# A two-block sequence mixer with adaptive normalisation, recurrence, attention and gated branches

A Trainium2 kernel in Tile, and a series of changes to it. Each change is traced through the code, then its result is given.

The kernel normalises a 512 by 1024 input, scales and shifts it per channel with a modulation computed from `c`, and runs two blocks of projections, recurrent, attention, convolution and gated branches before a final norm. Weights stream in the order of `plan()` through raw buffers and are split into a high and a low part, so that most products are three matmul passes into one of eight PSUM banks. Working tiles come from numbered slots: `get` takes the front of a queue, `put` appends to its end, and each slot tag has one buffer. During startup the Vector and Scalar engines follow the code's order under `manual_schedule`; later, generator coroutines in `sides` are stepped between matmul items. Tracked reads and writes of each tile supply the waits between engines.

## The inputs

The reference program's inputs, by name, type and shape:

~~~text
x: float32 [1, 512, 1024]
c: float32 [1, 1024]
norm_pre_w: float32 [1, 1024]
ada_w: float32 [1, 1024, 3072]
ada_b: float32 [1, 3072]
w_in: float32 [1, 1024, 6144]
pool_w: float32 [1, 4, 256, 256]
pool_scale: float32 [1, 1024]
hgrn_lower_bounds: float32 [1, 1024]
hgrn_norm_w: float32 [1, 128]
w_out: float32 [1, 2048, 1024]
norm_post_w: float32 [1, 1024]
norm_g_2: float32 [1, 1024]
w_in_2: float32 [1, 1024, 11208]
gm_ln_g_2: float32 [1, 512]
gm_ln_b_2: float32 [1, 512]
gm_w_s_2: float32 [1, 4, 128, 128]
gm_b_s_2: float32 [1, 4, 128]
dsa_kv_g_2: float32 [1, 128]
dsa_w_uk_2: float32 [1, 4, 128, 128]
dsa_w_uv_2: float32 [1, 4, 128, 128]
conv_w_2: float32 [1, 3, 512]
fox_b_f_2: float32 [1, 4]
w_branch_2: float32 [1, 4, 512, 1024]
w_out_2: float32 [1, 1024, 1024]
final_g_2: float32 [1024]
~~~

## The kernel

This version passes the check below. Parts that the changes do not touch are left out, as marked.

~~~python
from collections import deque
from contextlib import ExitStack
import numpy as np
import concourse.bass as bass
import concourse.tile as tile
from concourse import mybir
from concourse._compat import with_exitstack
F32 = mybir.dt.float32
F32R = mybir.dt.float32r
I32 = mybir.dt.int32
AF = mybir.ActivationFunctionType
ALU = mybir.AluOpType
AX = mybir.AxisListType
S = 512
NT = S // 128
EPS = 1e-6
HSCALE = 128 ** -0.5
NEG = -1e30
MARK = -3e38
RAW_W = 2048
RAWB = 3
WB = 3
LA = 2
NSLOT = 54
NSPAN = 2
R1 = 1.5
R2 = 1.6
ORD = "u4 u5 gp4 u6 gp5 u7 gp6 gp7 pw1 g6 g7"
GP = 6
GS = 3
DM = 1
C_U, C_GP, C_Q, C_F, C_I, C_GH = 0, 1024, 2048, 3072, 4096, 5120
(P_AU, P_AV, P_AZ, P_BQ, P_BC, P_BQI, P_BKI, P_BWI, P_BZ, P_CB, P_CC, P_CX, P_CZ,
 P_DQ, P_DK, P_DV, P_DF, P_DZ, P_G) = (
    0, 512, 1024, 1536, 2048, 2176, 2432, 2496, 2500, 3012, 3524, 4036, 4548,
    5060, 5572, 6084, 6596, 6600, 7112)
BRANCHES = (0, 2, 3, 1)
PRODUCTS = ((1, "11"), (5, "11"), (6, "11"), (3, "22"), (7, "12"), (2, "21"), (4, "11"))
MID = ("ki qi0 qi1 au0 az0 au1 az1 au2 az2 au3 az3 dv dq0 dk0 bc bq0 dq1 dk1 dz0 bq1 dq2 dk2 bq2 dq3 dk3 bq3 "
       "cc0 cx0 dz1 cb0 cz0 dz2 bz0 dz3 cc1 cx1 cb1 cz1 bz1 cc2 cx2 cb2 cz2 bz2 cc3 cx3 cb3 cz3 bz3").split()
def plan():
    def half(n, hf):
        return [f"wb{n}_{hf}_{j}" for j in range(2)]
    raws = []
    for j in range(4):
        raws.append([(f"s{2 * j}", 896), (f"s{2 * j + 1}", 896)])
    g = ["q3"] + [f"i0_{j}" for j in range(4)] + [f"g{i}" for i in range(4)]
    g += ["u0", "u1", "u2", "u3", "gp0", "gp1", "gp2", "gp3", "pw0"]
    g += [f"f{i}" for i in range(4, 8)] + [f"q{i}" for i in range(4, 8)]
    g += [f"i1_{j}" for j in range(4)] + ["g4", "g5"]
    g += ORD.split()
    g += [f"wp{h}_{j}" for h in range(2) for j in range(4)]
    g += [f"wh{h}_{j}" for j in range(4) for h in range(2)]
    g += [f"av_{j}" for j in range(4)]
    for nm in MID:
        g += [f"dv_{j}" for j in range(4)] if nm == "dv" else [nm]
    pairs = [g[i:i + 2] for i in range(0, len(g), 2)]
    for n in BRANCHES:
        pairs += [[f"B{n}_11"], [f"B{n}_12"], [f"B{n}_22"], half(n, 1), [f"B{n}_21"], half(n, 0)]
    pairs += [["w20_0", "w20_1"], ["w21_0", "w21_1"], ["w20_2", "w21_2"], ["w20_3", "w21_3"]]
    tail = [[(n, 2048 if n[0] == "B" else 1024) for n in p] for p in pairs]
    for i, (m, s) in enumerate(((0, "a"), (0, "b"), (1, "a"), (1, "b"))):
        tail.insert(GP + GS * i, [(f"adg{m}{s}", 2048)])
    return raws + tail
# ... lines 65 to 79 left out
):
    nc = tc.nc
    V, A, G, T = nc.vector, nc.scalar, nc.gpsimd, nc.tensor
    const = ctx.enter_context(tc.tile_pool(name="const", bufs=1))
    psum = ctx.enter_context(tc.tile_pool(name="psum", bufs=1, space=bass.MemoryType.PSUM))
    def act(o, i, func, **kw):
        return A.activation(o, i, func, **kw)
    class Slot:
        def __init__(self, i):
            self.i = i
            if i < NSLOT:
                t = const.tile([128, 512], F32, name=f"slot{i}", tag=f"slot{i}")[:]
            else:
                i -= NSLOT
                t = const.tile([128, 768], F32, name=f"span{i}", tag=f"span{i}")[:, 0:512]
# ... lines 95 to 98 left out
    def get():
        assert free_slots, "out of slots"
        s = Slot(free_slots.popleft())
        low[0] = min(low[0], len(free_slots))
        return s
    def put(*ss):
        for s in ss:
            free_slots.append(s.i)
    banks = deque(psum.tile([128, 512], F32, name=f"bank{i}") for i in range(8))
    def bget():
        assert banks, "out of banks"
        return banks.popleft()
    def bput(*bs):
        for b in bs:
            banks.append(b)
    spans = deque(const.tile([128, 768], F32, name=f"span{i}", tag=f"span{i}") for i in range(NSPAN))
    ratios = [const.tile([128, 128], F32, name=f"ratio{i}") for i in range(2)]
    v_i = [0]
    PV = const.tile([128, pv.shape[1]], F32, name="PV")
    CST = const.tile([128, 576], F32, name="CST")
    MSK = const.tile([128, msk.shape[1]], I32, name="MSK")
    ONES = const.tile([128, 128], F32R, name="ONES")
    dram = ctx.enter_context(tc.tile_pool(name="dram", bufs=1, space=bass.MemoryType.DRAM))
    CUM = dram.tile([4, 512], F32, name="CUM")
    SCANM = const.tile([128, 512], F32, name="SCANM")
    IDENT = CST[:, 0:128]
    BOT = CST[:, 128:256]
    CAUS = CST[:, 256:384]
    TRILT = CST[:, 384:512]
    CORR = CST[:, 512:576]
    SM = const.tile([128, 64], F32, name="SM")
    mv = const.tile([128, 8], F32, name="mv")
    LNRS = const.tile([128, 4], F32, name="lnrs")
    st6 = const.tile([128, NT, 6], F32, name="bnst")
    wi = const.tile([128, NT, 4], F32, name="wi")
    best = const.tile([128, 8], F32, name="best")
    cq = const.tile([128, NT, 4], F32, name="cq")
    EPST = const.tile([128, 1], F32, name="EPST")
    NST = 24
    ST = [const.tile([128, 8], F32, name=f"small{i}") for i in range(NST)]
    st_i = [0]
    def small(n):
        t = ST[st_i[0] % NST]
        st_i[0] += 1
        return t[:, 0:n]
    raws = plan()
    raw_t = [const.tile([128, RAW_W], F32, name=f"raw{i}") for i in range(RAWB)]
    whi = [const.tile([128, 1024], F32R, name=f"whi{i}") for i in range(WB)]
    wlo = [const.tile([128, 1024], F32R, name=f"wlo{i}") for i in range(WB)]
    HH = const.tile([128, 8, 512], F32R, name="HH")
    HL = const.tile([128, 8, 512], F32R, name="HL")
# ... lines 150 to 178 left out
        def __init__(self, tile_=None):
            self.t = tile_
            self.s = None if tile_ is not None else [get() for _ in range(4)]
        def at(self, o, w):
            if self.t is not None:
                return self.t[:, o:o + w]
            assert o % 512 == 0 and w == 512
            return self.s[o // 512].f
    pool = deque(Buf(t) for t in raw_t)
    raw_b = {}
    def width(w, *bufs):
        return w if all(b.t is not None for b in bufs) else 512
# ... lines 191 to 203 left out
    def add_buf():
        pool.append(Buf())
        dma_raw()
# ... lines 207 to 230 left out
    def pump(upto):
        while ws["split"] <= min(upto, len(flat) - 1):
            i = ws["split"]
            name, r, o, w = flat[i]
            if i in in_slots:
                hs, ls = [get(), get()], [get(), get()]
                for kk in range(2):
                    src = raw_b[r].at(o + kk * 512, 512)
                    with tc.high_priority():
                        A.activation(hs[kk].r, src, AF.Copy)
                        V.tensor_sub(ls[kk].r, src, hs[kk].r)
                in_slots[i] = hs, ls
                used(r)
                ws["split"] += 1
                continue
            if i not in split_ids:
                if i >= ws["next"]:
                    return
                ws["split"] += 1
                continue
            while ws["prep"] <= i + 1:
                prep(ws["prep"])
                ws["prep"] += 1
            s = split_ids[i] % WB
            b = raw_b[r]
            with tc.high_priority():
                n = width(w, b)
                for c in range(0, w, n):
                    A.activation(whi[s][:, c:c + n], b.at(o + c, n), AF.Copy)
                    V.tensor_sub(wlo[s][:, c:c + n], b.at(o + c, n), whi[s][:, c:c + n])
            used(r)
            ws["split"] += 1
    def wget(name, ahead=LA):
        i = ws["next"]
        assert flat[i][0] == name, (flat[i][0], name)
        ws["next"] += 1
        pump(i + ahead)
        if i in in_slots:
            return in_slots[i]
        s = split_ids[i] % WB
        return whi[s], wlo[s]
    def adaget(name):
        i = ws["next"]
        assert flat[i][0] == name, (flat[i][0], name)
        ws["next"] += 1
        return flat[i][1]
    def mm(o, l, r, start, stop, **kw):
        T.matmul(o, l, r, start=start, stop=stop, **kw)
    def mm3(o, lh, ll, rh, rl, start, stop):
        mm(o, lh, rh, start, False)
        mm(o, lh, rl, False, False)
        mm(o, ll, rh, False, stop)
    def proj(name, b):
        h, l = wget(name)
        for k in range(8):
            c = slice(k * 128, (k + 1) * 128)
            mm3(b[:], h[:, c], l[:, c], HH[:, k, :], HL[:, k, :], k == 0, k == 7)
    def rsqrt(y, v):
        n = v.shape[1]
        t = small(n)
        V.tensor_scalar(t.bitcast(I32), v.bitcast(I32), 1, None, op0=ALU.logical_shift_right)
        V.tensor_scalar(y.bitcast(I32), t.bitcast(I32), -1, 0x5F3759DF, op0=ALU.mult, op1=ALU.add)
        for _ in range(3):
            V.scalar_tensor_tensor(t, y, -0.5, y, op0=ALU.mult, op1=ALU.mult)
            V.tensor_mul(t, t, v)
            V.scalar_tensor_tensor(y, t, 1.5, y, op0=ALU.add, op1=ALU.mult)
    def split(dst_h, dst_l, src):
        act(dst_h, src, AF.Copy)
        V.tensor_sub(dst_l, src, dst_h)
    def split_slot(s):
        h, l = get(), get()
        split(h.r, l.r, s.f)
        put(s)
        return h, l
    def presplit(tiles, ks):
        for k in ks:
            if isinstance(tiles.get(k), Slot):
                tiles[k] = split_slot(tiles[k])
    def spread(b, w, hl):
        h, l = hl
        mm(b[:], w, h.r, True, False)
        mm(b[:], w, l.r, False, True)
        put(h, l)
    def bc(row, n=512):
        return bass.AP(tensor=rows.tensor, offset=rows.offset + row * 512, ap=[[0, 128], [1, n]])
    def load_x():
# ... lines 317 to 325 left out
    A.dma_start(CST[:, 0:128], cst[:, 0:128])
    A.dma_start(PV, pv)
    x0 = load_x()
    G.memset(EPST, EPS)
    EPSC = EPST[:, 0:1]
    one = get()
    G.memset(one.f[:, 0:128], 1.0)
    G.memset(SCANM, 1.0)
    G.memset(SCANM[:, ::64], 0.0)
    ada = []
    def load_ada(k):
        ada.append([get() for _ in range(4)])
        for i in range(4):
            nc.sync.dma_start(ada[k][i].f, adw[k, :, i * 512:(i + 1) * 512])
    for k in range(7):
        load_ada(k)
        if k % 2 == 0 and k // 2 < RAWB:
            dma_raw()
    nc.sync.dma_start(CST[:, 128:], cst[:, 128:576])
    nc.sync.dma_start(MSK, msk)
    (PV_NPW, PV_AB, PV_PS, PV_LB, PV_HN, PV_KVG, PV_CW, PV_C, PV_BF) = (
        0, 8, 24, 32, 40, 41, 42, 54, 62)
    SC_C = SM[:, 0:8]
    B1 = SM[:, 8:16]
    S1 = SM[:, 16:24]
    SH = SM[:, 24:32]
    LBC = SM[:, 32:40]
    OML = SM[:, 40:48]
    startup = ExitStack()
    startup.enter_context(tc.manual_schedule(engines={mybir.EngineType.DVE, mybir.EngineType.Activation}))
    sq = [get(), get()]
    xb = [bget() for _ in range(8)]
    cb = [get(), get()]
    ss = small(8)
    for h in range(2):
        r = slice(32 * h, 32 * h + 1)
        act(crow.f[r], crow.f[r], AF.Silu)
    act(SC_C, PV[:, PV_C:PV_C + 8], AF.Silu)
    V.tensor_copy(ONES, one.f[:, 0:128])
    warm = small(1)
    act(warm, EPSC, AF.Sqrt)
    for h in range(2):
        r = slice(32 * h, 32 * h + 1)
        mm(xb[6 + h][:], one.f[r, 0:128], crow.f[r, :], True, True)
    put(one, crow)
    rx = small(4)
    def rstd_x(t2, between):
        v, u = small(2), small(2)
        r = rx[:, t2]
        V.tensor_add(v, ss[:, t2], ss[:, 4 + t2.start:4 + t2.stop])
        act(r, v, AF.Sqrt, scale=1.0 / 1024, bias=EPSC)
        if t2.start == 0:
            act(cb[1].f, xb[7][:], AF.Copy)
        between()
        V.tensor_scalar(v, v, 1.0 / 1024, EPS, op0=ALU.mult, op1=ALU.add)
        V.reciprocal(r, r)
        V.scalar_tensor_tensor(u, r, -0.5, r, op0=ALU.mult, op1=ALU.mult)
        V.tensor_mul(u, u, v)
        V.scalar_tensor_tensor(r, u, 1.5, r, op0=ALU.add, op1=ALU.mult)
    def scale_x(t, h):
        if t == 3:
            act(x0[t][h].f, x0[t][h].f, AF.Copy, scale=rx[:, t:t + 1])
        else:
            V.tensor_scalar(x0[t][h].f, x0[t][h].f, rx[:, t:t + 1], None, op0=ALU.mult)
    junk = [get(), get()]
    mds = {}
    def ttr(k, i):
        if i == 0:
            mds[k] = small(4)
        V.tensor_tensor_reduce(junk[i % 2].f, ada[k][i].f, cb[i % 2].f, 1.0, 0.0, ALU.mult, ALU.add,
                               mds[k][:, i:i + 1])
        put(ada[k][i])
    for t in range(NT):
        act(sq[0].f, x0[t][0].f, AF.Square, accum_out=ss[:, t:t + 1])
        if t != 2:
            V.tensor_tensor_reduce(sq[1].f, x0[t][1].f, x0[t][1].f, 1.0, 0.0, ALU.mult, ALU.add, ss[:, 4 + t:5 + t])
        else:
            act(sq[0].f, x0[t][1].f, AF.Square, accum_out=ss[:, 4 + t:5 + t])
        if t == 0:
            V.tensor_copy(cb[0].f, xb[6][:])
        if t == 1:
            rstd_x(slice(0, 2), lambda: None)
            for h in range(2):
                scale_x(0, h)
    scale_x(1, 0)
    rstd_x(slice(2, 4), lambda: scale_x(1, 1))
    V.tensor_scalar(B1, PV[:, PV_AB + 8:PV_AB + 16], 1.0, None, op0=ALU.add)
    for t in range(2, NT):
        for h in range(2):
            scale_x(t, h)
    put(*sq)
    md0 = xb[7][:, 510:512]
    for t in range(NT):
        for k in range(8):
            T.transpose(xb[k][:, t * 128:(t + 1) * 128], x0[t][k // 4].f[:, k % 4 * 128:(k % 4 + 1) * 128], IDENT)
        put(*x0[t])
        if t == 1:
            for i in range(16):
                mm(md0[:, i // 8:i // 8 + 1], ada[0][i // 4].f[:, i % 4 * 128:(i % 4 + 1) * 128],
                   SC_C[:, i % 8:i % 8 + 1], i % 8 == 0, i % 8 == 7)
            put(*ada[0])
            V.tensor_add(SH[:, 0:1], md0[:, 0:1], PV[:, PV_AB:PV_AB + 1])
            V.tensor_scalar(S1[:, 0:1], md0[:, 1:2], B1[:, 0:1], PV[:, PV_NPW:PV_NPW + 1], op0=ALU.add, op1=ALU.mult)
    xnT = [get() for _ in range(8)]
    for k in range(8):
        kc = slice(k, k + 1)
        if k:
            for i in range(1, 4):
                ttr(k, i)
            md = mds[k]
            V.tensor_add(md[:, 0:2], md[:, 0::2], md[:, 1::2])
            V.tensor_add(SH[:, kc], md[:, 0:1], PV[:, PV_AB + k:PV_AB + k + 1])
            V.tensor_scalar(S1[:, kc], md[:, 1:2], B1[:, kc], PV[:, PV_NPW + k:PV_NPW + k + 1],
                            op0=ALU.add, op1=ALU.mult)
        else:
            V.tensor_copy(xnT[1].f, xb[1][:])
        pump(k)
        xk = xnT[k].f if k else xb[0][:]
        act(HH[:, k, :], xk, AF.Identity, scale=S1[:, kc], bias=SH[:, kc])
        if k == 0:
            act(xnT[2].f, xb[2][:], AF.Copy)
        act(xnT[k].f, xk, AF.Identity, scale=S1[:, kc], bias=SH[:, kc])
        if k == 0:
            for i in (3, 4, 5, 6, 7):
                if i in (3, 5):
                    V.tensor_copy(xnT[i].f, xb[i][:])
                else:
                    act(xnT[i].f, xb[i][:], AF.Copy)
            bput(*(xb[i] for i in (1, 2, 3, 0, 4, 5, 6, 7)))
            sacc = [bget() for _ in range(7)]
        if k < 7:
            ttr(k + 1, 0)
        G.tensor_sub(HL[:, k, :], xnT[k].f, HH[:, k, :])
        if k == 1:
            load_ada(7)
        put(xnT[k])
        wh, wl = wget(f"s{k}", 0)
        passes = ((wh, HH, True, False), (wl, HH, False, False), (wh, HL, False, True))
        if k == 0:
            order = [(0, passes[0]), (1, passes[0]), (0, passes[1]), (1, passes[1])]
            order += [(o, p) for o in range(2, 7) for p in passes[0:2]] + [(o, passes[2]) for o in range(7)]
        else:
            order = [(o, p) for p in passes for o in range(7)]
        for o, (w_, h_, first, last) in order:
            mm(sacc[o][:], w_[:, o * 128:(o + 1) * 128], h_[:, k, :], first and k == 0, last and k == 7)
    lbt, lbr = small(8), small(8)
    V.tensor_sub(lbt, PV[:, PV_LB:PV_LB + 8], PV[:, PV_LB:PV_LB + 8])
    act(lbt, lbt, AF.Exp)
    V.reciprocal(lbr, lbt)
    V.tensor_mul(lbt, lbt, lbr)
    V.tensor_sub(LBC, lbt, lbt)
    V.tensor_scalar(OML, LBC, -1.0, 1.0, op0=ALU.mult, op1=ALU.add)
    startup.close()
    def acc_cols(acc, srcs, kk0, total):
        w = srcs[0].shape[1]
        for i, src in enumerate(srcs):
            kk = kk0 + i
            c = SC_C[:, kk:kk + 1]
            if kk == 0:
                V.tensor_scalar(acc[:, 0:w], src, c, None, op0=ALU.mult)
            else:
                V.scalar_tensor_tensor(acc[:, 0:w], src, c, acc[:, 0:w], op0=ALU.mult, op1=ALU.add)
    put(*junk, *cb)
    facc, qacc = sacc[0:4], sacc[4:7]
    lf, kt, qt, vt, gt = {}, {}, {}, {}, {}
    mixH, mixP = {}, {}
    def f_evac(h, b):
        s, k = get(), get()
        act(s.f, b[:], AF.Sigmoid)
        act(k.f, b[:], AF.Sigmoid, scale=-1.0)
        bput(b)
        G.tensor_scalar(k.f, k.f, OML[:, h:h + 1], None, op0=ALU.mult)
        lf[h], kt[h] = s, k
    def f_log(h):
        s = lf[h]
        act(s.f, s.f, AF.Ln, scale=OML[:, h:h + 1], bias=LBC[:, h:h + 1])
    def q_evac(h, b):
        q = get()
        act(q.f, b[:], AF.Copy)
        bput(b)
        qt[h] = q
# ... lines 507 to 512 left out
    def halves(ap, hf):
        v = ap.rearrange("p (b t) -> p b t", t=2 * hf)
        return v[:, :, 0:hf], v[:, :, hf:2 * hf]
# ... lines 516 to 534 left out
    def chunk_mm(bank, l, r):
        for c in range(NT):
            cs = slice(c * 128, (c + 1) * 128)
            mm(bank[:, cs], l.f[:, cs], r.f[:, cs], True, True)
    def quarters(hf, b, q, k):
        kd, v = get(), spans.popleft()
# ... lines 541 to 563 left out
    def quarters_mm(bs, kd, v):
        for c in range(NT):
            mm(bs[c // 2][:, c % 2 * 192:(c % 2 + 1) * 192], kd.f[:, c * 128:(c + 1) * 128],
               v[:, c * 192:(c + 1) * 192], True, True)
        put(kd)
        spans.append(v)
# ... lines 570 to 582 left out
    def half_mm(bank, l, r):
        for c in range(NT):
            mm(bank[0:64, c * 64:(c + 1) * 64], l(c), r(c), True, True)
    def half_merge(at, bank, hf):
        a3 = at.f.rearrange("p (c t) -> p c t", t=128)
# ... lines 588 to 591 left out
    def hgrn(h):
# ... lines 593 to 598 left out
        act(e.f[:, 256:512], lo_, AF.Exp, scale=-0.5)
        V.tensor_tensor_scan(b.f, SCANM, l.f, 0.0, op0=ALU.mult, op1=ALU.add)
        def par(s, i):
            return s.f.rearrange("p (b t) -> p b t", t=2)[:, :, i]
# ... lines 603 to 705 left out
    sides = []
    waiting = deque()
    def start_sides(limit):
        while waiting and len(sides) < limit and waiting[0][0]():
            sides.append(waiting.popleft()[1]())
    def step(g):
        try:
            next(g)
        except StopIteration:
            sides.remove(g)
    def step_sides(limit):
        start_sides(limit)
        for g in list(sides):
            step(g)
    credit = [0.0]
    def run(items, limit=2, rate=None, every=1):
        for i, (fetch, mmf, ev) in enumerate(items):
# ... lines 723 to 725 left out
            else:
                start_sides(limit)
                credit[0] += R1 if len(waiting) + len(sides) > 4 else R2
                while credit[0] >= 1.0 and sides:
                    credit[0] -= 1.0
# ... lines 731 to 742 left out
        def mmf():
            hold["b"] = bget()
            proj(name, hold["b"])
# ... lines 746 to 763 left out
            def ev():
                for t in range(NT):
                    evac(t, hold["b"][t])
                    bput(hold["b"][t])
            items.append((None, mmf, ev if j == 3 else None))
        return items
    def i_evac(g):
        def ev(t, b):
            s = get()
            act(s.f, b[:], AF.Copy)
            vt.setdefault(g, []).append(s)
        return ev
# ... lines 776 to 866 left out
    def both(first, item):
        def mmf():
            first()
            item[1]()
        return (item[0], mmf, item[2])
    def gate_load(m, part):
        def load():
            r = flat[names.index(f"adg{m}{part}")][1]
            gadw[m, part] = [get() for _ in range(4)]
            for i, t in enumerate(gadw[m, part]):
                nc.sync.dma_start(t.f, wts[r, :, i * 512:(i + 1) * 512])
# ... lines 878 to 901 left out
    GN = []
    XT = {}
    names = [f[0] for f in flat]
    start = names.index("q3")
    for h in range(8):
        waiting.append((lambda h=h: h in qt and h in lf and h // 4 in vt and len(vt[h // 4]) == 4 and h in gt
                        if False else (h in qt and h in lf and len(vt.get(h // 4, ())) == 4),
                        lambda h=h: hgrn(h)))
# ... lines 910 to 941 left out
        def ev():
            for t in range(NT):
                XT[t, h] = get()
                act(XT[t, h].f, wp_banks[h][t][:], AF.Copy)
                bput(wp_banks[h][t])
# ... lines 947 to 979 left out
    run(build_items(), rate=1)
    while sides or waiting:
        step_sides(2)
    free_slots.extend(range(NSLOT, NSLOT + NSPAN))
    def load_row(r):
        row = [get(), get()]
        for h in range(2):
            nc.sync.dma_start(row[h].f, bc(r + h))
        return row
    ROW = load_row(4)
# ... lines 990 to 1034 left out
    def scale_row(row):
        for h in range(2):
            act(row[h].f, row[h].f, AF.Copy, scale=-0.5)
    more = []
    def rstd(src, to, row, parts=None):
        ss2, v, r, u = small(3), small(1), small(1), small(1)
        j = get()
        if parts:
            act(j.f, src[0].f, AF.Square, accum_out=ss2[:, 0:1])
            V.tensor_mul(to[0].f, src[0].f, row[0].f)
            for p, b in enumerate(parts):
                c = slice(256 * p, 256 * p + 256)
                V.tensor_add(src[1].f[:, c], src[1].f[:, c], b[:, 0:256])
                act(j.f[:, c], src[1].f[:, c], AF.Square, accum_out=ss2[:, 1 + p:2 + p])
                V.tensor_mul(to[1].f[:, c], src[1].f[:, c], row[1].f[:, c])
                if p == 0:
                    V.tensor_add(ss2[:, 0:1], ss2[:, 0:1], ss2[:, 1:2])
        else:
            for h in range(2):
                act(j.f, src[h].f, AF.Square, accum_out=ss2[:, h:h + 1])
            V.tensor_mul(to[0].f, src[0].f, row[0].f)
        put(j)
        V.tensor_add(v, ss2[:, 0:1], ss2[:, 2:3] if parts else ss2[:, 1:2])
        act(r, v, AF.Sqrt, scale=1.0 / 1024, bias=EPSC)
        if not parts:
            V.tensor_mul(to[1].f, src[1].f, row[1].f)
        V.tensor_scalar(v, v, 1.0 / 1024, EPS, op0=ALU.mult, op1=ALU.add)
        V.reciprocal(r, r)
        V.scalar_tensor_tensor(u, r, v, r, op0=ALU.mult, op1=ALU.mult)
        V.scalar_tensor_tensor(r, u, -3.0, r, op0=ALU.add, op1=ALU.mult)
        return r
    def after1(t, bk):
# ... lines 1067 to 1076 left out
        act(xs[t][1].f, xs[t][1].f, AF.Copy, scale=r)
    def XT_of(t):
        return [XT[t, 0], XT[t, 1]]
    def norm_T(t):
# ... lines 1081 to 1125 left out
    XD = dram.tile([512, 1024], F32, name="XD")
    def x_block(t, h):
        return XD[t * 128:(t + 1) * 128, h * 512:(h + 1) * 512]
# ... lines 1129 to 1133 left out
    D = {}
# ... lines 1135 to 1145 left out
        def ev(b):
            s = get()
            act(s.f, b[:], AF.Silu)
            bput(b)
            D[key] = s
# ... lines 1151 to 1260 left out
    def attn(ready, pre, logits, soft, val, val3, done):
# ... lines 1262 to 1265 left out
        for i in range(len(units) + 2):
# ... lines 1267 to 1318 left out
            yield
    def dsa():
        wu, wv = get(), get()
        nc.sync.dma_start(wu.f, wukT)
# ... lines 1323 to 1367 left out
        def pre(h):
            q3[h] = get(), get()
            split(q3[h][0].r, q3[h][1].r, ql[h].f)
# ... lines 1371 to 1386 left out
        def val(h, kk):
            return ctok.f[:, kk * 128:(kk + 1) * 128]
        def val3(h, kk):
            return [s_.r[:, kk * 128:(kk + 1) * 128] for s_ in ct3]
        def done(h, ob):
# ... lines 1392 to 1404 left out
            yb[1, h] = s
        yield from attn(lambda h: h in ql, pre, logits, soft, val, val3, done)
        put(wvh, wvl, c, *c3, ctok, *ct3, *bias_slots)
    def fox():
        kt_ = D["ki"]
        r = slice(96, 100)
        y, e, a = get(), get(), get()
        V.tensor_scalar(y.f[r], kt_.f[r], PV[r, PV_BF:PV_BF + 1], None, op0=ALU.add)
        act(e.f[r], y.f[r], AF.Abs)
        act(e.f[r], e.f[r], AF.Exp, scale=-1.0)
        V.tensor_scalar(y.f[r], y.f[r], 0.0, None, op0=ALU.min)
        V.tensor_scalar(a.f[r], e.f[r], 1.0, None, op0=ALU.add)
        yield
        V.scalar_tensor_tensor(e.f[r], a.f[r], -1.0, e.f[r], op0=ALU.add, op1=ALU.subtract)
        act(a.f[r], a.f[r], AF.Ln)
        V.tensor_sub(y.f[r], y.f[r], a.f[r])
# ... lines 1421 to 1423 left out
        cu = kt_
        V.tensor_tensor_scan(cu.f[r], on.f[r], y.f[r], 0.0, op0=ALU.mult, op1=ALU.add)
        put(y, e, a, on)
        yield
        tb = bget()
        for t in range(NT):
            cs = slice(t * 128, (t + 1) * 128)
            T.transpose(tb[:, cs], cu.f[:, cs], IDENT)
        act(cq[:], tb[:].rearrange("p (j f) -> p j f", f=128)[:, :, 96:100], AF.Copy)
        bput(tb)
# ... lines 1434 to 1436 left out
        def load_cum(h):
            if h < 4 and h not in ck:
                ck[h] = get()
                nc.sync.dma_start(ck[h].f, CUM[h:h + 1, :].to_broadcast([128, 512]))
# ... lines 1441 to 1444 left out
        def pre(h):
            load_cum(h)
            for key, to in (("dq", q3), ("dk", k3)):
                to[h] = get(), get()
                split(to[h][0].r, to[h][1].r, D[key, h].f)
        def logits(h, j, b):
            n = 128 * (j + 1)
            if j == 0:
                mm(b[:, 0:n], D["dq", h].f[:, 0:128], D["dk", h].f[:, 0:n], True, True)
                put(D["dq", h], D["dk", h])
            else:
                js = slice(j * 128, (j + 1) * 128)
                mm3(b[:, 0:n], q3[h][0].r[:, js], q3[h][1].r[:, js], k3[h][0].r[:, 0:n], k3[h][1].r[:, 0:n],
                    True, True)
        def soft(h, j, b, p):
            n = 128 * (j + 1)
            mx = small(1)
            V.scalar_tensor_tensor(p.f[:, 0:n], b[:, 0:n], cq[:, j, h:h + 1], ck[h].f[:, 0:n],
                                   op0=ALU.add, op1=ALU.subtract)
            ds_ = slice(j * 128, (j + 1) * 128)
            V.tensor_add(p.f[:, ds_], p.f[:, ds_], CAUS)
# ... lines 1466 to 1469 left out
        def val(h, kk):
            return D["dv", kk].f[:, h * 128:(h + 1) * 128]
        def val3(h, kk):
            return [s_.r[:, h * 128:(h + 1) * 128] for s_ in D["dv3", kk]]
        def done(h, ob):
# ... lines 1475 to 1479 left out
            yb[3, h] = z
        yield from attn(lambda h: ("dk", h) in D, pre, logits, soft, val, val3, done)
        put(D["dv", 1], D["dv", 3], *D["dv3", 0], *D["dv3", 1], *D["dv3", 2])
        D["fox"] = True
    def conv_items(i):
        hold = {}
        def cx_evac(b):
# ... lines 1487 to 1490 left out
            def cw(j):
                return PV[:, PV_CW + 4 * j + i:PV_CW + 4 * j + i + 1]
            V.tensor_scalar(t.f, y.f, cw(2), None, op0=ALU.mult)
            V.scalar_tensor_tensor(t.f[:, 1:512], y.f[:, 0:511], cw(1), t.f[:, 1:512], op0=ALU.mult, op1=ALU.add)
            V.scalar_tensor_tensor(t.f[:, 2:512], y.f[:, 0:510], cw(0), t.f[:, 2:512], op0=ALU.mult, op1=ALU.add)
            put(y)
            hold["t"] = t
        def cb_evac(b):
            t = hold["t"]
            V.tensor_mul(t.f, t.f, b[:])
            bput(b)
        def cz_evac(b):
            t = hold["t"]
            z = get()
            act(z.f, b[:], AF.Silu)
            bput(b)
            V.tensor_mul(t.f, t.f, z.f)
            put(z)
            yb[2, i] = t
        return [b_item(f"cc{i}", copy_evac(("cc", i))), b_item(f"cx{i}", cx_evac),
                b_item(f"cb{i}", cb_evac), b_item(f"cz{i}", cz_evac)]
    def dv_evac(t, b):
        if t < 3:
            D["dv3", t] = get(), get()
            split(D["dv3", t][0].r, D["dv3", t][1].r, b[:])
        if t % 2:
            D["dv", t] = get()
            act(D["dv", t].f, b[:], AF.Copy)
    waiting.append((lambda: True, gmlp))
    waiting.append((lambda: "ki" in D and ("qi", 3) in D, topk))
    waiting.append((lambda: True, fox))
    waiting.append((lambda: ("bq", 0) in D, dsa))
    sg = {}
    mg = {}
    merged = {}
    def A_(hl, i, j):
        return hl[:, 4 * j:4 * j + 4, 256 * i:256 * i + 256]
    sums = {}
    def pair(s, q):
        return s[q].f.rearrange("p (k t) -> p k t", t=256)
    def sums_work():
        def room(n):
            while len(free_slots) < n:
                yield
        def qv(hl, i, j, q):
            return A_(hl, i, j)[:, 2 * q:2 * q + 2, :]
        def split_sum(name, s):
            sums[name] = tuple(zip(*[split_slot(x) for x in s]))
        s1, s2, s3, s4 = [], [], [], []
        for q in range(2):
            yield from room(6)
            s1.append(get())
            d = pair(s1, q)
# ... lines 1544 to 1554 left out
        yield from room(6)
        split_sum("S1", s1)
        yield
        for q in range(2):
# ... lines 1559 to 1582 left out
        put(*s4)
        sums["S4"] = True
        while raw_more[0]:
            yield from room(10)
# ... lines 1587 to 1590 left out
    def presplit_yb(n):
        presplit(yb, [(n, k) for k in range(4)])
# ... lines 1593 to 1629 left out
    def merged_T(hf, ks):
        bs = [bget() for _ in ks]
        for b, k in zip(bs, ks):
            for t in range(NT):
                T.transpose(b[:, t * 128:(t + 1) * 128], mg[t, hf].f[:, k * 128:(k + 1) * 128], IDENT)
        for b, k in zip(bs, ks):
            h, l = get(), get()
# ... lines 1637 to 1642 left out
    def strassen_gate(n):
        X, Y, Z = [], [], []
        p1, p5, u2 = [], [], []
        last = n == BRANCHES[-1]
        def need(name):
            while name not in sums:
                assert sides
                step_sides(4)
        def stat(p, k, ts_):
# ... lines 1652 to 1654 left out
            if p == 3:
                return A_(HH, 1, 0)[:, k, ts_], A_(HL, 1, 0)[:, k, ts_]
            hs, ls = sums[{5: "S1", 6: "S2", 7: "S3"}[p]]
            return tuple(pair(x, k // 2).bitcast(F32R)[:, k % 2, ts_] for x in (hs, ls))
        def copies(to, banks_):
            for t in range(2):
                s = get()
                act(s.f, banks_[t][:], AF.Copy)
                to.append(s)
# ... lines 1664 to 1675 left out
        def product(p):
            to = {1: X, 6: X, 7: X, 4: X, 5: Z, 3: Z, 2: Y}[p]
            opens = p in (1, 5, 2)
            def item(j):
                def mmf():
                    if p in (5, 6, 7, 3):
                        need({5: "S1", 6: "S2", 7: "S3", 3: "S4"}[p])
                    if j == 0 and opens:
                        to.extend(bget() for _ in range(2))
                    h, l = wget(f"P{p}n{n}_{j}")
                    for kk in range(2):
                        k = 2 * j + kk
                        c = slice(kk * 512, (kk + 1) * 512)
                        for t in range(2):
                            ah, al = stat(p, k, slice(t * 128, (t + 1) * 128))
                            go = {} if opens else {"skip_group_check": True}
                            mm(to[t][:], ah, h[:, c], opens and k == 0, False, **go)
                            mm(to[t][:], ah, l[:, c], False, False, **go)
                            mm(to[t][:], al, h[:, c], False, k == 3, **go)
                def ev():
                    if p == 1:
                        copies(p1, X)
                        presplit_yb(n)
                    elif p == 5:
                        copies(p5, Z)
                    elif p == 6:
                        copies(u2, X)
                    elif p == 3:
                        out(0, 1, u2, Z, True)
                    elif p == 7:
                        out(1, 1, p5, X, False)
                    elif p == 2:
                        out(0, 0, p1, Y, True)
                    else:
                        out(1, 0, None, X, True)
                    if last and p in (5, 6, 7):
                        for x in sums[{5: "S1", 6: "S2", 7: "S3"}[p]]:
                            put(*x)
                return (None, mmf, ev if j == 1 else None)
# ... lines 1715 to 1720 left out
        if last:
            a4 = [a4[0], (None, lambda: merged_T(1, (0, 1)), None), a4[1], (None, lambda: merged_T(1, (2, 3)), None)]
        return r + a4 + wb_items(n, 0)
    conv = [conv_items(i) for i in range(4)]
    items = []
    for nm in MID:
        if nm == "dv":
            items += a_items("dv", dv_evac)
        elif nm in ("ki", "bc"):
            items.append(b_item(nm, copy_evac(nm)))
        else:
# ... lines 1732 to 1738 left out
            else:
                items.append(b_item(nm, copy_evac((pre, i), HSCALE if pre == "dq" else None)))
    waiting.append((lambda: "fox" in D, sums_work))
    run(items, limit=4)
    D["mid"] = True
    items = []
    for n in BRANCHES:
        items += strassen_gate(n)
    run(items, limit=4, every=2)
    while sides:
        step_sides(4)
    assert not waiting
    put(D.pop("ki"))
    ROW = load_row(6)
    for t in range(NT):
        for h in range(2):
            XT[t, h] = get()
            nc.sync.dma_start(XT[t, h].f, x_block(t, h))
    scale_row(ROW)
    def after2(t, bk):
        z = [get(), get()]
        for h in range(2):
            V.tensor_add(XT[t, h].f, XT[t, h].f, bk[h][:])
        bput(*bk)
        r = rstd(XT_of(t), z, ROW, more)
        bput(*more)
        put(*XT_of(t))
        for h in range(2):
            if h:
                act(z[h].f, z[h].f, AF.Copy, scale=r)
            else:
                V.tensor_scalar(z[h].f, z[h].f, r, None, op0=ALU.mult)
            eng = A if h else nc.sync
            eng.dma_start(out[t * 128:(t + 1) * 128, h * 512:(h + 1) * 512], z[h].f)
            put(z[h])
    wout_final("w2", merged, after2, (4, 5, 6, 7, 0, 1, 2, 3), ((0, 0), (1, 0), (0, 1), (1, 1)),
               lambda: merged_T(0, (0, 1, 2, 3)))
def _pack(inp):
    def cols(w, idx):
        return w[:, idx]
    def B(w):
        return w.reshape(8, 128, 128).transpose(1, 0, 2).reshape(128, 1024)
    def Ak(w, j, c0, width=512):
        return w[j * 256:(j + 1) * 256, c0:c0 + width].reshape(2, 128, width).transpose(1, 0, 2).reshape(128, 2 * width)
    w1 = inp["w_in"][0]
    w2 = inp["w_in_2"][0]
    ada = inp["ada_w"][0]
    wo = inp["w_out"][0]
    wo2 = inp["w_out_2"][0]
# ... lines 1788 to 1792 left out
    def b1(c):
        return lambda i: B(w1[:, c + i * 128:c + (i + 1) * 128])
    def b2(c):
        return lambda i: B(w2[:, c + i * 128:c + (i + 1) * 128])
    one = {"u": b1(C_U), "gp": b1(C_GP), "q": b1(C_Q), "f": b1(C_F), "g": b1(C_GH),
           "qi": b2(P_BQI), "bq": b2(P_BQ), "dq": b2(P_DQ), "dk": b2(P_DK), "au": b2(P_AU),
           "az": b2(P_AZ), "cc": b2(P_CC), "cx": b2(P_CX), "cb": b2(P_CB), "cz": b2(P_CZ),
           "dz": b2(P_DZ), "bz": b2(P_BZ)}
    def item(name):
        if name.startswith("adg"):
            m, s = int(name[3]), "ab".index(name[4])
            a = ada[s * 512:(s + 1) * 512, 2048 + m * 512:2048 + (m + 1) * 512]
            return a.reshape(4, 128, 512).transpose(1, 0, 2).reshape(128, 2048)
        if name[0] == "s":
            k = int(name[1])
            r = slice(k * 128, (k + 1) * 128)
            return np.concatenate([w1[r, C_F:C_F + 512], w1[r, C_Q:C_Q + 384]], axis=1)
        if name.startswith("pw"):
            p = int(name[2])
            return pw[2 * p:2 * p + 2].reshape(2, 2, 128, 256).transpose(2, 0, 1, 3).reshape(128, 1024)
        if name.startswith("wp") or name.startswith("wh"):
            h, j = int(name[2]), int(name[4])
            return Ak(wo[0:1024] if name[1] == "p" else wo[1024:2048], j, h * 512)
        if name.startswith("w2"):
            return Ak(wo2, (int(name[4]) + 2) % 4, int(name[2]) * 512)
        if name.startswith("wb"):
            n, hf, j = int(name[2]), int(name[4]), int(name[6])
            return Ak(wb[n], j, hf * 512)
        if name[0] == "B":
            n, i, j = int(name[1]), int(name[3]) - 1, int(name[4]) - 1
            a = w2[i * 512:(i + 1) * 512, P_G + n * 1024 + j * 512:P_G + n * 1024 + (j + 1) * 512]
            return a.reshape(4, 128, 512).transpose(1, 0, 2).reshape(128, 2048)
        if name.startswith("av_"):
            return Ak(w2, int(name[3]), P_AV)
        if name.startswith("dv_"):
            return Ak(w2, int(name[3]), P_DV)
        if name[0] == "i":
            return Ak(w1, int(name[3]), C_I + int(name[1]) * 512)
        if name == "ki":
            return B(kiw)
        if name == "bc":
            return B(w2[:, P_BC:P_BC + 128])
        pre = name.rstrip("0123456789")
        return one[pre](int(name[len(pre):]))
    raws = plan()
    wts = np.zeros((len(raws), 128, RAW_W), np.float32)
    for r, items in enumerate(raws):
        o = 0
        for name, w in items:
            wts[r, :, o:o + w] = item(name)
            o += w
    ad = ada[:, 0:2048].reshape(1024, 2, 8, 128).transpose(2, 3, 1, 0).reshape(8, 128, 2048).copy()
    ad[0] = ada[:, 0:2048].reshape(8, 128, 2, 8, 128)[:, :, :, 0].transpose(1, 2, 0, 3).reshape(128, 2048)
    def col(v):
        return v.reshape(-1, 128).T
    bf = np.zeros((128, 1), np.float32)
    bf[96:100, 0] = inp["fox_b_f_2"][0]
    ab = inp["ada_b"][0]
    pv = np.concatenate([
        col(inp["norm_pre_w"][0]), col(ab[0:2048]), col(inp["pool_scale"][0]),
        col(inp["hgrn_lower_bounds"][0]), col(inp["hgrn_norm_w"][0]), col(inp["dsa_kv_g_2"][0]),
        col(inp["conv_w_2"][0].reshape(-1)), col(inp["c"][0]), bf], axis=1)
    rows = np.concatenate([
        inp["norm_post_w"][0], ab[2048:3072], inp["norm_g_2"][0], inp["final_g_2"],
        inp["gm_ln_g_2"][0], inp["gm_ln_b_2"][0], inp["gm_b_s_2"][0].reshape(-1), inp["c"][0]])
    wsT = inp["gm_w_s_2"][0].transpose(2, 0, 1).reshape(128, 512)
    wukT = inp["dsa_w_uk_2"][0].transpose(2, 0, 1).reshape(128, 512)
    wuv = inp["dsa_w_uv_2"][0].transpose(1, 0, 2).reshape(128, 512)
    return wts, ad, pv, rows, wsT, wukT, wuv
def _constants():
    i = np.arange(128)
    s, t = i[:, None], i[None, :]
    ident = (s == t).astype(np.float32)
    bot = ((s == t) | ((t % 2 == 1) & (s == t - 1))).astype(np.float32)
# ... lines 1867 to 1875 left out
def kernel(**inputs):
# ... lines 1877 to 1885 left out
    for name, a in named:
        a = np.ascontiguousarray(a)
        arrays[f"in_{name}_dram"] = a
        args.append(nc.dram_tensor(f"in_{name}_dram", a.shape, mybir.dt.from_np(a.dtype), kind="ExternalInput").ap())
    args.append(nc.dram_tensor("out_0_dram", (S, 1024), F32, kind="ExternalOutput").ap())
    with tile.TileContext(nc) as tc:
        kernel_body(tc, *args)
    r = _run(nc, [arrays], core_ids=[0])
    return np.asarray(r.results[0]["out_0_dram"]).reshape(1, S, 1024)
~~~

## The check

Each version is built for the chip and then run in the instruction-level simulator with its race detector on. The run must end, and the outputs must be finite and agree with the reference within bounds. A version can fail by a data race (a PSUM bank conflict among them), a semaphore race, a deadlock, NaN or inf, wrong values, a read of memory that it has not written, or a refusal by the build. The simulator fills memory that was never written with NaN and refuses most reads of bytes that still belong to an earlier tile. Tile gives a tile its slot at its first write; tiles of one tag take their slots in the order in which the code first writes them, while other ready work may be reordered; a deadlock over slots is found when the kernel is built.

## Change 1, to the kernel above

~~~diff
--- before.py
+++ after.py
@@ -462,8 +462,7 @@
         wh, wl = wget(f"s{k}", 0)
         passes = ((wh, HH, True, False), (wl, HH, False, False), (wh, HL, False, True))
         if k == 0:
-            order = [(0, passes[0]), (1, passes[0]), (0, passes[1]), (1, passes[1])]
-            order += [(o, p) for o in range(2, 7) for p in passes[0:2]] + [(o, passes[2]) for o in range(7)]
+            order = [(o, p) for o in range(7) for p in passes[0:2]] + [(o, passes[2]) for o in range(7)]
         else:
             order = [(o, p) for p in passes for o in range(7)]
         for o, (w_, h_, first, last) in order:
@@ -475,6 +474,7 @@
     V.tensor_mul(lbt, lbt, lbr)
     V.tensor_sub(LBC, lbt, lbt)
     V.tensor_scalar(OML, LBC, -1.0, 1.0, op0=ALU.mult, op1=ALU.add)
+    act(SC_C, PV[:, PV_C:PV_C + 8], AF.Silu)
     startup.close()
     def acc_cols(acc, srcs, kk0, total):
         w = srcs[0].shape[1]
~~~

The change makes the first startup block issue both leading passes of `sacc[0]` before those of `sacc[1]`, and adds a second Silu of the `PV_C` columns into `SC_C` before `startup.close()`. Two things are to be checked: whether each `sacc` bank still receives its `start` matmul first and every pass once, and whether the second write of `SC_C` leaves every reader the same value.

`passes` holds three entries: `(wh, HH, True, False)`, `(wl, HH, False, False)` and `(wh, HL, False, True)`. For k = 0 the new list issues entries 0 and 1 for o = 0 to 6, which is 14 matmuls, and then entry 2 for the same seven, 21 in all. Each o appears once per entry, and entry 0 precedes the others. `first and k == 0` puts the start flag on entry 0 alone. Every `sacc[o]` is a full bank of 512 fp32 columns, so one start flag clears no other sum. The Trainium skill's page "TensorE: Matmul & The Clock Gate" states that matmuls start and complete in program order, and tracked writes keep the passes of one bank in the code's order, so each bank is started before it is added to.

Both Silu activations read `PV[:, PV_C:PV_C + 8]`, and no printed line writes `PV` after its load. They write the same eight columns of `SM`. The `md0` matmuls read `SC_C` before the second write in code, and that tracked read orders the write behind them. `acc_cols` is defined after it and finds the same Silu of `c` in all eight columns.

Verdict: it passes the check.

Result: the version passed the check.

## Change 2, to the kernel above

~~~diff
--- before.py
+++ after.py
@@ -23,6 +23,7 @@
 LA = 2
 NSLOT = 54
 NSPAN = 2
+WARM = 9
 R1 = 1.5
 R2 = 1.6
 ORD = "u4 u5 gp4 u6 gp5 u7 gp6 gp7 pw1 g6 g7"
@@ -36,7 +37,7 @@
     5060, 5572, 6084, 6596, 6600, 7112)
 BRANCHES = (0, 2, 3, 1)
 PRODUCTS = ((1, "11"), (5, "11"), (6, "11"), (3, "22"), (7, "12"), (2, "21"), (4, "11"))
-MID = ("ki qi0 qi1 au0 az0 au1 az1 au2 az2 au3 az3 dv dq0 dk0 bc bq0 dq1 dk1 dz0 bq1 dq2 dk2 bq2 dq3 dk3 bq3 "
+MID = ("ki qi0 qi1 au0 az0 au1 az1 au2 az2 au3 az3 bc dv dq0 dk0 bq0 dq1 dk1 dz0 bq1 dq2 dk2 bq2 dq3 dk3 bq3 "
        "cc0 cx0 dz1 cb0 cz0 dz2 bz0 dz3 cc1 cx1 cb1 cz1 bz1 cc2 cx2 cb2 cz2 bz2 cc3 cx3 cb3 cz3 bz3").split()
 def plan():
     def half(n, hf):
@@ -414,18 +415,25 @@
         for h in range(2):
             scale_x(t, h)
     put(*sq)
-    md0 = xb[7][:, 510:512]
+    for i in range(WARM):
+        mm(xb[i % 6][:, 384:512], SCANM[:, 0:128], IDENT, True, True)
+    md0 = xb[7][:, 511:512]
+    order = [(0, k) for k in range(8)] + [(t, k) for t in range(1, NT) for k in range(7)] + [(t, 7) for t in range(1, NT)]
+    for t, k in order:
+        T.transpose(xb[k][:, t * 128:(t + 1) * 128], x0[t][k // 4].f[:, k % 4 * 128:(k % 4 + 1) * 128], IDENT)
+        if (t, k) == (0, 7):
+            for i in range(8):
+                mm(md0, ada[0][2 + i // 4].f[:, i % 4 * 128:(i % 4 + 1) * 128], SC_C[:, i:i + 1], i == 0, i == 7)
+            put(*ada[0][2:4])
+            mdc = small(1)
+            V.tensor_copy(mdc, md0)
+            for i in range(2):
+                ttr(0, i)
+            V.tensor_add(mds[0][:, 0:1], mds[0][:, 0:1], mds[0][:, 1:2])
+            V.tensor_add(SH[:, 0:1], mds[0][:, 0:1], PV[:, PV_AB:PV_AB + 1])
+            V.tensor_scalar(S1[:, 0:1], mdc, B1[:, 0:1], PV[:, PV_NPW:PV_NPW + 1], op0=ALU.add, op1=ALU.mult)
     for t in range(NT):
-        for k in range(8):
-            T.transpose(xb[k][:, t * 128:(t + 1) * 128], x0[t][k // 4].f[:, k % 4 * 128:(k % 4 + 1) * 128], IDENT)
         put(*x0[t])
-        if t == 1:
-            for i in range(16):
-                mm(md0[:, i // 8:i // 8 + 1], ada[0][i // 4].f[:, i % 4 * 128:(i % 4 + 1) * 128],
-                   SC_C[:, i % 8:i % 8 + 1], i % 8 == 0, i % 8 == 7)
-            put(*ada[0])
-            V.tensor_add(SH[:, 0:1], md0[:, 0:1], PV[:, PV_AB:PV_AB + 1])
-            V.tensor_scalar(S1[:, 0:1], md0[:, 1:2], B1[:, 0:1], PV[:, PV_NPW:PV_NPW + 1], op0=ALU.add, op1=ALU.mult)
     xnT = [get() for _ in range(8)]
     for k in range(8):
         kc = slice(k, k + 1)
@@ -1519,7 +1527,7 @@
     waiting.append((lambda: True, gmlp))
     waiting.append((lambda: "ki" in D and ("qi", 3) in D, topk))
     waiting.append((lambda: True, fox))
-    waiting.append((lambda: ("bq", 0) in D, dsa))
+    waiting.append((lambda: "bc" in D, dsa))
     sg = {}
     mg = {}
     merged = {}
@@ -1760,8 +1768,7 @@
         for h in range(2):
             V.tensor_add(XT[t, h].f, XT[t, h].f, bk[h][:])
         bput(*bk)
-        r = rstd(XT_of(t), z, ROW, more)
-        bput(*more)
+        r = rstd(XT_of(t), z, ROW)
         put(*XT_of(t))
         for h in range(2):
             if h:
@@ -1841,8 +1848,7 @@
         for name, w in items:
             wts[r, :, o:o + w] = item(name)
             o += w
-    ad = ada[:, 0:2048].reshape(1024, 2, 8, 128).transpose(2, 3, 1, 0).reshape(8, 128, 2048).copy()
-    ad[0] = ada[:, 0:2048].reshape(8, 128, 2, 8, 128)[:, :, :, 0].transpose(1, 2, 0, 3).reshape(128, 2048)
+    ad = ada[:, 0:2048].reshape(1024, 2, 8, 128).transpose(2, 3, 1, 0).reshape(8, 128, 2048)
     def col(v):
         return v.reshape(-1, 128).T
     bf = np.zeros((128, 1), np.float32)
~~~

The change adds warm-up matmuls, reorders the startup transposes, computes block 0's shift with `ttr`, starts `dsa` earlier, calls `rstd` without `more`, and drops the repacking of `ad[0]`. Two things are to be checked: whether `ada[0][2:4]` holds the layout the `md0` matmuls contract with `SC_C`, and whether every partial sum kept in `more` still reaches the output.

`_pack` now leaves `ad[0]` as the general reshape gives it: row p, column j*1024 + m holds `ada[m, j*1024 + p]`. That suits `ttr`, which multiplies along a row by `cb`, so the shift is right. The `md0` matmuls take `ada[0][2 + i // 4]` as stationary operand against `SC_C[:, i:i + 1]`. The Trainium skill's page "TensorE: Matmul & The Clock Gate" gives a matmul as `lhsT.T @ rhs`, so the sum runs over partitions. Partitions here are output channels, while `SC_C` has the entries of `c` there. Each 128 by 128 block is contracted along the wrong axis. `mdc` carries this into `S1[:, 0:1]`, the scale of `HH[:, 0, :]`, which every `proj` reads.

`rstd` adds the banks given as `parts` into `src[1]`, 256 columns each, before it squares and multiplies those columns. `after2` now passes none, so the `else` branch uses `XT[t, 1]` as it stands, and no printed line adds the banks in `more`. Wherever `more` holds banks, output columns 512 to 1023 lose those sums. The scale fault comes first, at startup; both end in wrong values in `out`.

Verdict: it gives wrong values.

Result: the version gave wrong values.

~~~text
output 0 (1, 512, 1024): relative error 4.380e-01 (under 2e-2 is asked for); farthest at (0, 489, 532): -2.0010993480682373 for 1.5829962491989136
~~~

## Change 3, to the kernel above

This one passes the check and is taken as given; a later change starts from it.

~~~diff
--- before.py
+++ after.py
@@ -23,6 +23,7 @@
 LA = 2
 NSLOT = 54
 NSPAN = 2
+WARM = 9
 R1 = 1.5
 R2 = 1.6
 ORD = "u4 u5 gp4 u6 gp5 u7 gp6 gp7 pw1 g6 g7"
@@ -36,7 +37,7 @@
     5060, 5572, 6084, 6596, 6600, 7112)
 BRANCHES = (0, 2, 3, 1)
 PRODUCTS = ((1, "11"), (5, "11"), (6, "11"), (3, "22"), (7, "12"), (2, "21"), (4, "11"))
-MID = ("ki qi0 qi1 au0 az0 au1 az1 au2 az2 au3 az3 dv dq0 dk0 bc bq0 dq1 dk1 dz0 bq1 dq2 dk2 bq2 dq3 dk3 bq3 "
+MID = ("ki qi0 qi1 au0 az0 au1 az1 au2 az2 au3 az3 bc dv dq0 dk0 bq0 dq1 dk1 dz0 bq1 dq2 dk2 bq2 dq3 dk3 bq3 "
        "cc0 cx0 dz1 cb0 cz0 dz2 bz0 dz3 cc1 cx1 cb1 cz1 bz1 cc2 cx2 cb2 cz2 bz2 cc3 cx3 cb3 cz3 bz3").split()
 def plan():
     def half(n, hf):
@@ -414,18 +415,25 @@
         for h in range(2):
             scale_x(t, h)
     put(*sq)
-    md0 = xb[7][:, 510:512]
+    for i in range(WARM):
+        mm(xb[i % 6][:, 384:512], SCANM[:, 0:128], IDENT, True, True)
+    md0 = xb[7][:, 511:512]
+    order = [(0, k) for k in range(8)] + [(t, k) for t in range(1, NT) for k in range(7)] + [(t, 7) for t in range(1, NT)]
+    for t, k in order:
+        T.transpose(xb[k][:, t * 128:(t + 1) * 128], x0[t][k // 4].f[:, k % 4 * 128:(k % 4 + 1) * 128], IDENT)
+        if (t, k) == (0, 7):
+            for i in range(8):
+                mm(md0, ada[0][2 + i // 4].f[:, i % 4 * 128:(i % 4 + 1) * 128], SC_C[:, i:i + 1], i == 0, i == 7)
+            put(*ada[0][2:4])
+            mdc = small(1)
+            V.tensor_copy(mdc, md0)
+            for i in range(2):
+                ttr(0, i)
+            V.tensor_add(mds[0][:, 0:1], mds[0][:, 0:1], mds[0][:, 1:2])
+            V.tensor_add(SH[:, 0:1], mds[0][:, 0:1], PV[:, PV_AB:PV_AB + 1])
+            V.tensor_scalar(S1[:, 0:1], mdc, B1[:, 0:1], PV[:, PV_NPW:PV_NPW + 1], op0=ALU.add, op1=ALU.mult)
     for t in range(NT):
-        for k in range(8):
-            T.transpose(xb[k][:, t * 128:(t + 1) * 128], x0[t][k // 4].f[:, k % 4 * 128:(k % 4 + 1) * 128], IDENT)
         put(*x0[t])
-        if t == 1:
-            for i in range(16):
-                mm(md0[:, i // 8:i // 8 + 1], ada[0][i // 4].f[:, i % 4 * 128:(i % 4 + 1) * 128],
-                   SC_C[:, i % 8:i % 8 + 1], i % 8 == 0, i % 8 == 7)
-            put(*ada[0])
-            V.tensor_add(SH[:, 0:1], md0[:, 0:1], PV[:, PV_AB:PV_AB + 1])
-            V.tensor_scalar(S1[:, 0:1], md0[:, 1:2], B1[:, 0:1], PV[:, PV_NPW:PV_NPW + 1], op0=ALU.add, op1=ALU.mult)
     xnT = [get() for _ in range(8)]
     for k in range(8):
         kc = slice(k, k + 1)
@@ -1519,7 +1527,7 @@
     waiting.append((lambda: True, gmlp))
     waiting.append((lambda: "ki" in D and ("qi", 3) in D, topk))
     waiting.append((lambda: True, fox))
-    waiting.append((lambda: ("bq", 0) in D, dsa))
+    waiting.append((lambda: "bc" in D, dsa))
     sg = {}
     mg = {}
     merged = {}
@@ -1842,7 +1850,7 @@
             wts[r, :, o:o + w] = item(name)
             o += w
     ad = ada[:, 0:2048].reshape(1024, 2, 8, 128).transpose(2, 3, 1, 0).reshape(8, 128, 2048).copy()
-    ad[0] = ada[:, 0:2048].reshape(8, 128, 2, 8, 128)[:, :, :, 0].transpose(1, 2, 0, 3).reshape(128, 2048)
+    ad[0, :, 1024:] = ada[:, 1024:1152].reshape(8, 128, 128).transpose(1, 0, 2).reshape(128, 1024)
     def col(v):
         return v.reshape(-1, 128).T
     bf = np.zeros((128, 1), np.float32)
~~~

## Change 4, on top of change 3

~~~diff
--- before.py
+++ after.py
@@ -437,16 +437,13 @@
     xnT = [get() for _ in range(8)]
     for k in range(8):
         kc = slice(k, k + 1)
-        if k:
-            for i in range(1, 4):
-                ttr(k, i)
-            md = mds[k]
-            V.tensor_add(md[:, 0:2], md[:, 0::2], md[:, 1::2])
-            V.tensor_add(SH[:, kc], md[:, 0:1], PV[:, PV_AB + k:PV_AB + k + 1])
-            V.tensor_scalar(S1[:, kc], md[:, 1:2], B1[:, kc], PV[:, PV_NPW + k:PV_NPW + k + 1],
-                            op0=ALU.add, op1=ALU.mult)
-        else:
-            V.tensor_copy(xnT[1].f, xb[1][:])
+        for i in range(1, 4):
+            ttr(k, i)
+        md = mds[k]
+        V.tensor_add(md[:, 0:2], md[:, 0::2], md[:, 1::2])
+        V.tensor_add(SH[:, kc], md[:, 0:1], PV[:, PV_AB + k:PV_AB + k + 1])
+        V.tensor_scalar(S1[:, kc], md[:, 1:2], B1[:, kc], PV[:, PV_NPW + k:PV_NPW + k + 1],
+                        op0=ALU.add, op1=ALU.mult)
         pump(k)
         xk = xnT[k].f if k else xb[0][:]
         act(HH[:, k, :], xk, AF.Identity, scale=S1[:, kc], bias=SH[:, kc])
@@ -454,8 +451,8 @@
             act(xnT[2].f, xb[2][:], AF.Copy)
         act(xnT[k].f, xk, AF.Identity, scale=S1[:, kc], bias=SH[:, kc])
         if k == 0:
-            for i in (3, 4, 5, 6, 7):
-                if i in (3, 5):
+            for i in (1, 3, 4, 5, 6, 7):
+                if i in (1, 3, 5):
                     V.tensor_copy(xnT[i].f, xb[i][:])
                 else:
                     act(xnT[i].f, xb[i][:], AF.Copy)
~~~

The change runs the `ttr` reductions and the `SH` and `S1` updates for block 0 as for the other blocks, and moves the copy into `xnT[1]` later. Two things are to be checked: whether the slots of `ada[0]` are still held when `ttr(0, i)` reads them and are returned only once, and whether `mds[0]` then yields block 0's correct shift and scale.

`ttr` ends with `put(ada[k][i])`. In the version it starts from, the transpose loop already runs `put(*ada[0][2:4])`, `ttr(0, 0)` and `ttr(0, 1)`, so all four slots are back. The new loop runs `ttr(0, i)` for i = 1, 2, 3 and appends three numbers again, though each tag has one buffer.

After `load_ada(7)` the queue reads: two from `sq`, `ada[0]` 2, 3, 0, 1, eight from `x0`, then `ada[0][1]` again. `f_evac` takes two per head, so the sixth get is `kt[2]`. The eight of `f_evac`, three of `q_evac` and one for `q3` leave the fifteenth to `vt[0][2]`. Its first write waits for `kt[2]`, which is released after `hgrn(2)`. With `limit=2`, that starts only once `hgrn(0)` or `hgrn(1)` has left `sides`, and it draws slots they gave back. Those are released after products with `vt[0]`, which includes the waiting tile. The circle closes.

`mds[0]` is wrong too: column 0 already holds both shift halves, so the second counts twice. The build stops before any value exists.

Verdict: it deadlocks.

Result: the version deadlocked.

~~~text
DeadlockException: Deadlock detected!
Tile slot11_787 (needed by I-788, InstActivation from kernel.py::87) is waiting for a slot of tag 'slot11' (without tag= or offset=, a tile's tag is its name) of pool 'const' (bufs=1); all of that tag's slots are held by slot11_625.
Tile slot43_1388 (needed by I-1394, InstTensorScalarPtr from kernel.py::605) is waiting for a slot of tag 'slot43' (without tag= or offset=, a tile's tag is its name) of pool 'const' (bufs=1); all of that tag's slots are held by slot43_1140.
Tile slot32_1757 (needed by I-1761, InstDMACopy from kernel.py::882) is waiting for a slot of tag 'slot32' (without tag= or offset=, a tile's tag is its name) of pool 'const' (bufs=1); all of that tag's slots are held by slot32_1390.
[cut]
~~~

## Change 5, to the kernel above

~~~diff
--- before.py
+++ after.py
@@ -23,6 +23,7 @@
 LA = 2
 NSLOT = 54
 NSPAN = 2
+WARM = 5
 R1 = 1.5
 R2 = 1.6
 ORD = "u4 u5 gp4 u6 gp5 u7 gp6 gp7 pw1 g6 g7"
@@ -360,7 +361,6 @@
     for h in range(2):
         r = slice(32 * h, 32 * h + 1)
         act(crow.f[r], crow.f[r], AF.Silu)
-    act(SC_C, PV[:, PV_C:PV_C + 8], AF.Silu)
     V.tensor_copy(ONES, one.f[:, 0:128])
     warm = small(1)
     act(warm, EPSC, AF.Sqrt)
~~~

The change adds a constant `WARM` and removes the startup activation that writes Silu of the `PV_C` columns into `SC_C`. Two things are to be checked: whether `SC_C` is written before the matmuls into `md0` read it, and whether `acc_cols` still finds Silu of `c` in the columns of `SC_C` it uses.

`SC_C` is `SM[:, 0:8]`. The printed writers of `SM` are those of `B1` (columns 8 to 15), `S1`, `SH`, `LBC` and `OML` (16 to 47). The removed `act(SC_C, PV[:, PV_C:PV_C + 8], AF.Silu)` was the only printed write of columns 0 to 7. The Silu that stays, on `crow.f[r]`, works in a slot and reaches `cb` through `xb[6]` and `xb[7]`; it never touches `SM`. `WARM` is read by no printed line.

The first reader comes at t == 1 of the transpose loop: `mm(md0[:, i // 8:i // 8 + 1], ...)` takes `SC_C[:, i % 8:i % 8 + 1]` as moving operand. At i = 0 it reads column 0 of `SM` on 128 partitions, and nothing has written those bytes, so the run breaks there, on `SM`.

`acc_cols` takes `c = SC_C[:, kk:kk + 1]` from the same columns, but it is defined after startup, so the matmul meets the gap first. Were the read allowed, the shift and scale of block 0 would be made from bytes that no line wrote.

Verdict: it reads memory that it has not written, or goes out of bounds.

Result: the version read memory that it had not written, or went out of bounds.

~~~text
RuntimeError: Attempt to read data for sbuf tensor SM_81 (id: 15) accessed memory that's uninitialized
~~~

## Change 6, to the kernel above

~~~diff
--- before.py
+++ after.py
@@ -23,6 +23,7 @@
 LA = 2
 NSLOT = 54
 NSPAN = 2
+WARM = 5
 R1 = 1.5
 R2 = 1.6
 ORD = "u4 u5 gp4 u6 gp5 u7 gp6 gp7 pw1 g6 g7"
@@ -36,7 +37,7 @@
     5060, 5572, 6084, 6596, 6600, 7112)
 BRANCHES = (0, 2, 3, 1)
 PRODUCTS = ((1, "11"), (5, "11"), (6, "11"), (3, "22"), (7, "12"), (2, "21"), (4, "11"))
-MID = ("ki qi0 qi1 au0 az0 au1 az1 au2 az2 au3 az3 dv dq0 dk0 bc bq0 dq1 dk1 dz0 bq1 dq2 dk2 bq2 dq3 dk3 bq3 "
+MID = ("ki qi0 qi1 au0 az0 au1 az1 au2 az2 au3 az3 bc dv dq0 dk0 bq0 dq1 dk1 dz0 bq1 dq2 dk2 bq2 dq3 dk3 bq3 "
        "cc0 cx0 dz1 cb0 cz0 dz2 bz0 dz3 cc1 cx1 cb1 cz1 bz1 cc2 cx2 cb2 cz2 bz2 cc3 cx3 cb3 cz3 bz3").split()
 def plan():
     def half(n, hf):
~~~

The change adds a constant `WARM` and moves `bc` ahead of `dv` in `MID`, leaving the start condition of `dsa` as it was. Two things are to be checked: whether the weight order and pairing from `plan` still match the `wget` calls and the packing of `wts`, and whether the free slots suffice while `D["bc"]` is held from its earlier evacuation.

`plan` builds `g` from `MID`, `_pack` fills `wts` by walking `plan()`, and the items are built by `for nm in MID`, so one string sets all three orders. In `g`, 74 names stand before this stretch, an even number. The pairs (`dv_0`, `dv_1`), (`dv_2`, `dv_3`), (`dq0`, `dk0`), (`bc`, `bq0`) become (`bc`, `dv_0`), (`dv_1`, `dv_2`), (`dv_3`, `dq0`), (`dk0`, `bq0`). Each name is 1024 wide, so every pair still fills 2048 columns, and later pairs stay put. `run` walks the items in order, so the name assert in `wget` holds.

`bc` occupies one slot. `dv_evac` takes six slots for t < 3 and two for odd t, eight in all, only at its fourth item. After one to three items of the stretch the new order holds one slot more, while those eight are still untaken. After four it holds 1 against 8, after five 9 against 9, after six 10 against 10, after seven 11 against 11. `dsa` still starts on `("bq", 0) in D`, with `D["bc"]` written before it.

Verdict: it passes the check.

Result: the version passed the check.
